# A change to a kernel

A Trainium2 kernel in Tile. Each change is traced through the code before it is run; then its result is given, and at the end why.

## The inputs

From the reference program:

~~~python
D_MODEL = 1024
BATCH = 1
SEQ = 512
DEPTH = 2
GRID_W = 64
CTX_LEN = 256
N_EVEN = (DEPTH + 1) // 2
N_ODD = DEPTH // 2
N_SUB = 3
N_MOD = 3 * N_SUB
D_FF = ((8 * D_MODEL // 3) + 255) // 256 * 256
FFN_RES = 0.5
LRU_WIDTH = D_MODEL // 2
LRU_BW = 64
LRU_BLOCKS = LRU_WIDTH // LRU_BW
LRU_C = 8.0
CONV_W = 4
WIN_HD = 64
WIN_HEADS = (D_MODEL // 2) // WIN_HD
WIN_KV = WIN_HEADS // 4
WIN_G = WIN_HEADS // WIN_KV
WINDOW = 128
GLB_HD = 128
GLB_HEADS = D_MODEL // GLB_HD
GLB_KV = GLB_HEADS // 4
GLB_G = GLB_HEADS // GLB_KV
Q_BLOCK = 128
ROPE_THETA = 10000.0
EPS = 1e-6
EVEN_SPLITS = (LRU_WIDTH, LRU_WIDTH, WIN_HEADS * WIN_HD, WIN_KV * WIN_HD, WIN_KV * WIN_HD)
ODD_SPLITS = (GLB_HEADS * GLB_HD, GLB_KV * GLB_HD, GLB_KV * GLB_HD)
EVEN_IN = sum(EVEN_SPLITS)
ODD_IN = sum(ODD_SPLITS)
EVEN_OUT = LRU_WIDTH + WIN_HEADS * WIN_HD
ODD_OUT = GLB_HEADS * GLB_HD
kernel_name = 'hybrid_dit_rglru_window_axial_block'
~~~

The reference program's inputs, by name, type and shape:

~~~text
x: float32 [1, 512, 1024]
c: float32 [1, 1024]
ctx: float32 [1, 256, 1024]
c_ctx: float32 [1024]
w_ada: float32 [2, 1024, 9216]
b_ada: float32 [2, 9216]
norm_pre: float32 [2, 3, 1024]
norm_post: float32 [2, 3, 1024]
ffn_w_gate: float32 [2, 2, 1024, 2816]
ffn_w_up: float32 [2, 2, 1024, 2816]
ffn_w_down: float32 [2, 2, 2816, 1024]
even_w_in: float32 [1, 1024, 1792]
even_conv_w: float32 [1, 4, 512]
even_conv_b: float32 [1, 512]
lru_w_a: float32 [1, 2, 8, 64, 64]
lru_b_a: float32 [1, 2, 512]
lru_w_x: float32 [1, 2, 8, 64, 64]
lru_b_x: float32 [1, 2, 512]
lru_lambda: float32 [1, 2, 512]
attn_sink: float32 [1, 8]
even_w_out: float32 [1, 1024, 1024]
odd_w_in: float32 [1, 1024, 1536]
odd_q_norm: float32 [1, 128]
odd_k_norm: float32 [1, 128]
odd_w_out: float32 [1, 1024, 1024]
~~~

## The kernel

This version passes the check below. Parts that the changes do not touch are left out, as marked.

~~~python
import numpy as np
import concourse.bass as bass
import concourse.tile as tile
from concourse import mybir
F32 = mybir.dt.float32
F32R = mybir.dt.float32r
AF = mybir.ActivationFunctionType
ALU = mybir.AluOpType
AX = mybir.AxisListType
P = 128
D = 1024
KD = D // P
T = 512
CTX = 256
DFF = 2816
NF = DFF // P
EPS = 1e-6
CH = 384
class Net:
    STAG = 4
    def __init__(self, tc, a, out, stop=99):
        self.tc, self.nc, self.a, self.out, self.stop = tc, tc.nc, a, out, stop
    def run(self):
        tc = self.tc
        with tc.tile_pool(name="sb", bufs=1) as sb, \
             tc.tile_pool(name="dr", bufs=1, space=bass.MemoryType.DRAM) as self.dp:
            self.cp = self.ws = self.up = self.bp = self.sb = sb
            self.pools, self.bg, self.later, self.rests = [], [], [], []
            self.pps = self.psum_pool("ps")
            self.psum_phase()
            self.consts()
            self.body()
            while self.pools:
                self.pools.pop().__exit__(None, None, None)
    def psum_pool(self, name):
        self.pools.append(self.tc.tile_pool(name=name, bufs=1, space=bass.MemoryType.PSUM, reuse_waits="tile"))
        return self.pools[-1].__enter__()
    def psum_phase(self, all=False):
        while len(self.pools) > (0 if all else 1):
            self.pools.pop().__exit__(None, None, None)
        self.nph = getattr(self, "nph", 0) + 1
        self.accs = 4 if all else 3
        self.pp = self.psum_pool(f"psum{self.nph}")
    def consts(self):
        nc, cp, a = self.nc, self.cp, self.a
        self.ident = cp.tile([P, P], F32, name="ident")
        nc.gpsimd.dma_start(self.ident, a["ident"])
        self.sc = cp.tile([P, KD, 32], F32, name="sc")
        nc.sync.dma_start(self.sc, a["cvec"])
        nc.scalar.activation(self.sc, self.sc, AF.Silu)
        self.mhalf = cp.tile([P, 8], F32, name="mhalf")
        nc.vector.memset(self.mhalf, -0.5)
        self.gpre = cp.tile([P, 6, KD], F32, name="gpre")
        nc.gpsimd.dma_start(self.gpre, a["gpre"])
        self.identr = cp.tile([P, P], F32R, name="identr")
# ... lines 56 to 58 left out
    def c3(self, shape, dt, name):
        return self.sb.tile(shape, dt, tag="c3", bufs=23, name=name)
    def late(self, ins):
        return self.tc.keep_in_program_order(ins)
    def ps(self, name):
        return self.pps.tile([P, 512], F32, tag="ps", bufs=2, name=name)
    def acc(self, name):
        return self.pp.tile([P, 1024], F32, tag="acc", bufs=self.accs, name=name)
    def ada(self, p):
        for _ in self.ada_steps(p):
            pass
    def tick(self, n=1):
        while n and self.bg:
            try:
                next(self.bg[0])
                n -= 1
            except StopIteration:
                self.bg.pop(0)
    def flush(self):
        self.tick(1 << 30)
    def ada_steps(self, p):
        nc, cp = self.nc, self.cp
        acc = self.adatile(f"ada{p}")
        for k in range(KD):
            raws = []
            for b in range(2):
                l, j = divmod(2 * p + b, 9)
                src, name = self.a["w_ada"][l, k * P:(k + 1) * P, j * D:(j + 1) * D], f"wa{p}_{k}{b}"
                if p > 2 or (p == 0 and k > 5):
                    for h in range(2):
                        if p == 0:
                            raws.append(self.c3([P, 512], F32, f"{name}{h}"))
                        else:
                            raws.append(self.ws.tile([P, 512], F32, tag=("whi", "wlo")[h], bufs=8, name=f"{name}{h}"))
# ... lines 93 to 96 left out
                t = self.spare.pop(0) if self.spare else self.ws.tile([P, D], F32, tag="raw", bufs=3, name=name)
# ... lines 98 to 105 left out
        adt = self.bp.tile([P, 2, 512], F32, tag="bu", bufs=2, name=f"adt{p}")
# ... lines 107 to 110 left out
        if any(k != 2 for k in kinds):
# ... lines 112 to 114 left out
            cols = cp.tile([P, 4, 2, 4], F32, name=f"cols{p}")
            nc.vector.tensor_copy(cols, tp.rearrange("p (q g w) -> p g w q", q=4, g=4)[:, :, 0:2, :])
            for b in range(2):
# ... lines 118 to 121 left out
                elif kinds[b] == 1:
                    gs = cp.tile([P, 2, 2, 4], F32, name=f"gs{i}")
# ... lines 124 to 128 left out
        for b in range(2):
# ... lines 130 to 135 left out
            gd = self.dp.tile([2, D], F32, name=f"gd{i}")
# ... lines 137 to 140 left out
    def load_gate(self, i, ctx=True):
        g = []
        for v in range(2 if ctx else 1):
            t = self.bp.tile([P, D], F32, tag=f"G{v}", name=f"G{i}_{v}")
            self.nc.gpsimd.dma_start(t, self.growd[i][v:v + 1, :].to_broadcast([P, D]))
            g.append(t)
        return g
    def raw(self, src, name):
        t = self.ws.tile([P, src.shape[-1]], F32, tag="raw", bufs=3, name=name)
        self.nc.sync.dma_start(t, src)
        return t
    def weights(self, src, name):
        raw = self.raw(src, name)
        n = src.shape[-1]
        return [self.split(raw[:, i:min(i + 512, n)], f"{name}_{i}") for i in range(0, n, 512)]
    def wtile(self, s, n, name):
        return self.ws.tile([P, n], F32R, tag="w" + s, bufs=8, name=name + s)
    def split(self, src, name):
        hi, lo = (self.wtile(s, src.shape[-1], name) for s in ("hi", "lo"))
        self.halves(hi, lo, src)
        return hi, lo
    def halves(self, hi, lo, src, eng=None):
        self.nc.scalar.activation(hi, src, AF.Copy)
        (eng or self.nc.vector).tensor_sub(lo, src, hi.bitcast(F32))
    def mm3(self, out, ah, al, bh, bl, first, last):
        mm = self.nc.tensor.matmul
        mm(out, lhsT=ah, rhs=bh, start=first, stop=False)
        mm(out, lhsT=ah, rhs=bl, start=False, stop=False)
        mm(out, lhsT=al, rhs=bh, start=False, stop=last)
    def rms_r(self, ss, n, name):
        nc = self.nc
        v = self.bp.tile([P, 1], F32, tag="tiny", bufs=12, name=name + "v")
        nc.vector.tensor_scalar(v, ss, 1.0 / n, EPS, op0=ALU.mult, op1=ALU.add)
        r = self.bp.tile([P, 1], F32, tag="tiny", bufs=12, name=name + "r")
        nc.gpsimd.tensor_tensor(r, v, self.mhalf[:, 0:1], op=ALU.pow)
        return r
    def new_u(self, nm, sizes=(CH, CH)):
        return [[self.up.tile([P, KD, n], F32R, tag=f"u{c}{s}", name=f"u{nm}_{c}{s}") for s in "hl"]
                for c, n in enumerate(sizes)]
    def make_u(self, x, z, t, i_shift, u, c, j, sums, name, early=None):
# ... lines 181 to 190 left out
        else:
            ut = bp.tile([P, KD, P], F32, tag="bu", bufs=2, name=name + "ut")
# ... lines 193 to 206 left out
    def junk(self, name):
        return self.bp.tile([P, D], F32, tag="junk", bufs=1, name=name + "q")
    def normed(self, x, z, name):
        nc = self.nc
        ss = self.bp.tile([P, 1], F32, tag="tiny", bufs=12, name=name + "ss")
        nc.scalar.activation(self.junk(name) if x is z else z, x, AF.Square, accum_out=ss)
        r = self.rms_r(ss, D, name)
        nc.gpsimd.tensor_scalar(z, x, r[:, 0:1], 1.0, op0=ALU.mult, op1=ALU.mult)
    def turned(self, tp, z, h):
        for q in range(4):
            k = 4 * h + q
            self.nc.tensor.transpose(tp[:, q * P:(q + 1) * P], z[:, k * P:(k + 1) * P], self.ident)
        return tp
    class Sums:
        def __init__(self, net, u, n, nm):
            self.net, self.u, self.n, self.nm = net, u, n, nm
            self.first, self.parts = {}, []
        def prepare(self):
            nc = self.net.nc
            for j in range(self.n // P):
                self.first[j] = [self.net.c3([P, 4, P], F32, f"b{h}{j}_{self.nm}") for h in range(2)]
                for h in range(2):
                    hi, lo = (x[:, 4 * h:4 * h + 4, j * P:(j + 1) * P].bitcast(F32) for x in self.u[0])
                    nc.gpsimd.tensor_add(self.first[j][h], hi, lo)
        def add(self, j, ut, z):
            nc = self.net.nc
            x1, x3 = (z[:, h * 512:(h + 1) * 512].rearrange("p (k n) -> p k n", k=4) for h in range(2))
            b11, b21 = self.first[j]
            b12, b22 = ut
            nc.vector.tensor_sub(x1, b12, b11)
            nc.gpsimd.tensor_sub(x3, b12, b22)
            nc.vector.tensor_sub(b11, b22, x1)
            nc.gpsimd.tensor_sub(b21, b21, b11)
            self.parts.append((j, (x1, b11, x3)))
        def most(self):
            self.tt = [[[self.net.c3([P, 2, self.n], F32R, f"t{i}{e}{q}_{self.nm}") for q in range(2)] for e in "hl"] for i in range(3)]
            for j, xs in self.parts:
                js = slice(j * P, (j + 1) * P)
                for (hi, lo), x in zip(self.tt, xs):
                    for q in range(2):
                        self.net.halves(hi[q][:, :, js], lo[q][:, :, js], x[:, 2 * q:2 * q + 2])
        def last(self):
            for j, (_, x) in self.first.items():
                self.net.halves(*(self.u[1][e][:, 0:4, j * P:(j + 1) * P] for e in range(2)), x)
    def boundary(self, t, y, g, xsrc, xdst, nxt, name):
        nc, bp = self.nc, self.bp
        g = g[1 if t < 2 else 0]
        y1 = bp.tile([P, D], F32, tag="by", bufs=3, name=name + "y")
        junk = self.junk(name)
        cut = [slice(0, 512), slice(512, D)]
        ss = bp.tile([P, 2], F32, tag="ss", bufs=6, name=name + "s")
# ... lines 258 to 263 left out
        def rest():
            x = bp.tile([P, D], F32, tag="bx", bufs=2, name=name + "x")
            nc.gpsimd.dma_start(x, xsrc(t))
            for c in cut if nxt is None else [slice(0, D)]:
                nc.vector.scalar_tensor_tensor(x[:, c], y1[:, c], r[:, 0:1], x[:, c], op0=ALU.mult, op1=ALU.add)
                if nxt is None:
                    nc.sync.dma_start(xdst(t)[:, c], x[:, c])
            if nxt is not None:
                nc.gpsimd.dma_start(xdst(t), x)
                self.make_u(x, y1, t, *nxt, name + "u")
        return rest
    def ffn(self, l, s, u, sums, tiles, gate, finish, hook=None, joint=False):
        nc = self.nc
        n = len(tiles[0]) * P
        hd = self.dp.tile([NF, P, 2 * n], F32, name=f"hd{l}{s}")
        h, w = {}, {}
        def weights(f):
            return [self.weights(self.a["wgu"][l, s, f, b], f"w{l}{s}{f}{b}") for b in range(2)]
        def products(f, c):
# ... lines 283 to 306 left out
        self.flush()
        g = self.load_gate(*gate)
        m = len(tiles[0])
        for c in range(1 if joint else 2):
            def lhs(k, c=c):
                t = self.c3([P, 2 * n if joint else n], F32, f"hr{l}{s}{c}_{k}")
                nc.sync.dma_start(t, hd[k] if joint else hd[k][:, c * n:(c + 1) * n])
                if not joint:
                    return self.hilo(t, f"hh{l}{s}{c}_{k}")
                hl = [self.c3([P, 2 * n], F32R, f"hh{l}{s}{e}_{k}") for e in "hl"]
                self.halves(*hl, t)
                return hl
            self.type2(f"d{l}{s}{c}", NF, lhs, 2 * m if joint else m,
                       lambda k: self.a["w_down"][l, s, k * P:(k + 1) * P, :],
                       lambda j, acc, c=c: finish(c + j // m, j % m, acc, g), hook=hook if c == 1 else None)
    def strassen(self, l, s, u, sums, n, hd, joint):
        nc = self.nc
# ... lines 324 to 327 left out
        def product(out, a, b, first):
            for k in range(4):
                ks = slice(k * P, (k + 1) * P)
                ah, al, bh, bl = a[0][:, ks], a[1][:, ks], b[0][k], b[1][k]
                mm = lambda x, y, **kw: nc.tensor.matmul(out, lhsT=x, rhs=y, skip_group_check=True, **kw)
                mm(ah, bh, start=first and k == 0, stop=False)
                mm(ah, bl, start=False, stop=False)
                mm(al, bh, start=False, stop=k == 3)
        def job(p, b, h):
# ... lines 337 to 347 left out
            y, z, x, y2 = (self.pp.tile([P, 512], F32, tag=t, bufs=2, name=f"{t}{i}{nm}")[:, 0:n]
                           for i, t in enumerate(("py", "pz", "px", "py")))
            self.tick()
            cp = [self.c3([P, 2, n], F32, f"cp{nm}{i}") for i in range(2)]
            def copy(i, src):
                t = cp[i // 2][:, i % 2]
                nc.scalar.activation(t, src, AF.Copy)
                return t
            def out(f, c, acc, t):
                hc = h[f][:, c * n:(c + 1) * n]
                nc.vector.tensor_add(t, acc, t)
                if b == 0:
                    nc.scalar.activation(hc, t, AF.Silu)
                else:
                    nc.vector.tensor_mul(hc, t, hc)
            product(x, a11, b11, True)
            u1 = copy(0, x)
            product(y, a12, b21, True)
            out(0, 0, y, u1)
            product(z, s1, t1, True)
            u5 = copy(1, z)
            product(x, s2, t2, False)
            u2 = copy(2, x)
            product(z, s4, b22, False)
            out(0, 1, z, u2)
            product(y2, a22, t4, True)
            u4 = copy(3, y2)
            product(x, s3, t3, False)
# ... lines 376 to 378 left out
        for p in range(1, NF // 2):
            h = [self.c3([P, 2 * n], F32, f"h{l}{s}_{2 * p + e}") for e in range(2)]
            for b in range(2):
                job(p, b, h)
# ... lines 383 to 385 left out
    def type2(self, nm, nk, lhs, nt, wsrc, finish, n=D, hook=None):
        nc = self.nc
        accs = [self.acc(f"{nm}a{j}") for j in range(nt)]
        last = []
        for k in range(nk):
            if k % 2 and self.later:
                self.later.pop(0)()
            if hook and k == nk // 2:
                hook()
            e = (k, self.weights(wsrc(k), f"{nm}w{k}"), lhs(k))
            self.rest()
            if k < nk - self.STAG:
                for j in range(nt):
                    self.t2mm(accs[j], e, j, nk, n)
            else:
                last.append(e)
        for j in range(nt):
            for half in [0, 512] if nt == 4 and j == 3 else [None]:
                for e in last:
                    self.t2mm(accs[j], e, j, nk, n, half)
            finish(j, accs[j])
    def rest(self):
        while self.rests:
            self.rests.pop(0)()
    def t2mm(self, acc, e, j, nk, n, half=None):
        mm = self.nc.tensor.matmul
        k, w, x = e
        js = slice(j * P, (j + 1) * P)
        for xi, ws in ((0, (0, 1)), (1, (0,))):
            for wi in ws:
                for h in range(0, n, 512) if half is None else [half]:
                    mm(acc[:, h:min(h + 512, n)], lhsT=x[xi][:, js], rhs=w[h // 512][wi], start=(k == 0 and xi == 0 and wi == 0),
                       stop=(k == nk - 1 and xi == 1))
    def type1(self, nm, src, nf, u, finish):
        for f0 in range(0, nf, 3):
            fs = range(f0, min(f0 + 3, nf))
            w = [self.weights(src(f), f"{nm}w{f}") for f in fs]
            self.rest()
            acc = [self.acc(f"{nm}a{f}") for f in fs]
            for c in range(2):
                for f in fs:
                    for k in range(KD):
                        ks = slice(k % 4 * P, (k % 4 + 1) * P)
                        wh, wl = w[f - f0][k // 4]
                        self.mm3(acc[f - f0][:, c * 512:c * 512 + CH], wh[:, ks], wl[:, ks],
                                 u[c][0][:, k, :], u[c][1][:, k, :], k == 0, k == KD - 1)
            for f in fs:
                finish(f, acc[f - f0])
    def hilo(self, src, name):
        n = src.shape[-1]
        t = self.c3([P, 2, n], F32R, name)
        self.nc.scalar.activation(t[:, 0], src, AF.Copy)
        self.nc.vector.tensor_sub(t[:, 1], src, t[:, 0].bitcast(F32))
        return t[:, 0], t[:, 1]
    def even_consts(self):
        nc, sb, a = self.nc, self.sb, self.a
        cw = sb.tile([P, 4, 5], F32, name="cw")
        self.late(nc.gpsimd.dma_start(cw, a["conv"]))
        gb = sb.tile([P, 16], F32, name="gb")
        self.late(nc.gpsimd.dma_start(gb, a["lrub"]))
        rope = self.c3([P, 2, 4, 64], F32, "rope")
        self.late(nc.gpsimd.dma_start(rope, a["rope_win"]))
        mask = self.c3([P, 2, P], F32, "mask")
        self.late(nc.gpsimd.dma_start(mask, a["mask"]))
        maskr = sb.tile([P, 2, P], F32R, name="maskr")
        nc.vector.tensor_copy(maskr, mask)
        sink = sb.tile([P, 8], F32, name="sink")
        self.late(nc.gpsimd.dma_start(sink, a["sink"].to_broadcast([P, 8])))
        nsink = sb.tile([P, 8], F32, name="nsink")
        nc.vector.tensor_scalar(nsink, sink, -1.0, None, op0=ALU.mult)
        self.ec = (cw, gb, rope, maskr, sink, nsink) + self.softplus8(a["lam"])
    def even(self, u, gate_i, finish):
        nc, sb, a = self.nc, self.sb, self.a
        cw, gb, rope, maskr, sink, nsink, nsp, psp = self.ec
        xc = []
        def conv(f, acc):
            xa = sb.tile([P, 774], F32, tag="by", bufs=3, name=f"xa{f}")
            for lo, hi in ((0, 2), (258, 261), (773, 774)):
                self.late(nc.gpsimd.memset(xa[:, lo:hi], 0.0))
            nc.scalar.activation(xa[:, 2:258], acc[:, 0:256], AF.Copy)
            nc.scalar.activation(xa[:, 261:389], acc[:, 256:384], AF.Copy)
            nc.scalar.activation(xa[:, 389:773], acc[:, 512:896], AF.Copy)
            x = self.c3([P, 768], F32, f"xc{f}")
            for t in range(4):
                for o, i, n in ((0, 0, 256), (256, 259, 512)):
                    if t == 0:
                        nc.vector.tensor_scalar(x[:, o:o + n], xa[:, i:i + n], cw[:, f, 0:1], cw[:, f, 4:5], op0=ALU.mult, op1=ALU.add)
                    else:
                        nc.vector.scalar_tensor_tensor(x[:, o:o + n], xa[:, i + t:i + t + n], cw[:, f, t:t + 1], x[:, o:o + n],
                                                       op0=ALU.mult, op1=ALU.add)
            xc.append(x)
        self.type1("xa", lambda f: a["wi1"][f], 4, u, conv)
        hs = [self.c3([P, 768], F32, f"hs{f}") for f in range(4)]
        def lru(f):
            gw = self.c3([P, 4, P], F32, f"gw{f}")
            self.late(nc.gpsimd.dma_start(gw, a["lruw"][f]))
            g = {}
            for d in range(2):
                for w in range(2):
                    acc = self.acc(f"lg{f}{d}{w}")
                    for c in range(2):
                        nc.tensor.matmul(acc[:, c * 512:c * 512 + CH], lhsT=gw[:, 2 * d + w, :],
                                         rhs=xc[f][:, c * CH:(c + 1) * CH], start=True, stop=True)
                    s = self.c3([P, 768], F32, f"lr{f}{d}{w}")
                    e = (d * 2 + w) * 4 + f
                    ins = nc.scalar.activation(s.rearrange("p (c n) -> p c n", c=2),
                                               acc.rearrange("p (c n) -> p c n", c=2)[:, :, 0:CH], AF.Sigmoid, bias=gb[:, e:e + 1])
                    if not g:
                        self.late(ins)
                    g[d, w] = s
            av, q = {}, {}
            for d in range(2):
                df = d * 4 + f
                av[d] = sb.tile([P, 768], F32, tag="bx", bufs=2, name=f"la{f}{d}")
                ins = nc.scalar.activation(av[d], g[d, 0], AF.Exp, scale=nsp[:, df:df + 1])
                if d == 0:
                    self.late(ins)
                nc.scalar.activation(g[d, 0], g[d, 0], AF.Tanh, scale=psp[:, df:df + 1])
                nc.gpsimd.tensor_mul(g[d, 1], g[d, 1], xc[f])
                q[d] = sb.tile([P, 768], F32, tag="by", bufs=3, name=f"lq{f}{d}")
                nc.vector.tensor_mul(q[d], av[d], av[d])
                nc.vector.scalar_tensor_tensor(g[d, 0], q[d], 1.0, g[d, 0], op0=ALU.add, op1=ALU.mult)
            for d in range(2):
                ins = nc.scalar.activation(g[d, 0], g[d, 0], AF.Sqrt)
                if d == 0:
                    self.late(ins)
                nc.vector.tensor_mul(g[d, 1], g[d, 1], g[d, 0])
            op = dict(op0=ALU.mult, op1=ALU.add)
            nc.vector.tensor_tensor_scan(hs[f], av[0], g[0, 1], 0.0, **op)
            rv = lambda x, lo, hi: x[:, lo:hi][:, ::-1]
            b, o = g[1, 1], q[1]
            nc.vector.tensor_tensor_scan(rv(o, 0, 256), rv(av[1], 0, 256), rv(b, 0, 256), 0.0, **op)
            nc.vector.tensor_tensor_scan(rv(o, 256, 768), rv(av[1], 256, 768), rv(b, 256, 768), o[:, 0:1], **op)
            nc.vector.tensor_add(hs[f], hs[f], o)
        ya = []
        def gate(f, acc):
            g = self.c3([P, 768], F32, f"ya{f}")
            nc.scalar.activation(g.rearrange("p (c n) -> p c n", c=2), acc.rearrange("p (c n) -> p c n", c=2)[:, :, 0:CH], AF.Copy)
            ya.append(g)
        for f in range(4):
            lru(f)
            self.type1(f"ga{f}", lambda _: a["wi1"][4 + f], 1, u, gate)
        kt = [[self.c3([P, 768], F32R, f"kt{s}{v}") for v in range(2)] for s in "hl"]
        qs, vs = {}, {}
        qst = {}
        def roped(src, t, name):
            nh = 10
            o = self.c3([P, nh * 64], F32, name)
            if t < 2:
                nc.scalar.activation(o, src, AF.Copy)
                return o
            t2 = self.c3([P, nh * 64], F32, name + "s")
            bc = lambda x: x.unsqueeze(1).to_broadcast([P, nh, x.shape[-1]])
            s3, o3 = src.rearrange("p (h d) -> p h d", h=nh), o.rearrange("p (h d) -> p h d", h=nh)
            t3 = t2.rearrange("p (h d) -> p h d", h=nh)
            nc.vector.tensor_mul(o3, s3, bc(rope[:, 0, t - 2, :]))
            nc.vector.tensor_mul(t3[:, :, 0::2], s3[:, :, 1::2], bc(rope[:, 1, t - 2, 0::2]))
            nc.vector.tensor_mul(t3[:, :, 1::2], s3[:, :, 0::2], bc(rope[:, 1, t - 2, 1::2]))
            nc.gpsimd.tensor_add(o, o, t2)
            return o
        def qkv(t, acc):
            qk = roped(acc[:, 0:640], t, f"qk{t}")
            q, k = qk[:, 0:512], qk[:, 512:640]
            qp = sb.tile([P, 8, 2, 64], F32R, tag="bu", bufs=2, name=f"qp{t}")
            q3 = q.rearrange("p (h d) -> p h d", h=8)
            nc.scalar.activation(qp[:, :, 0, :], q3, AF.Copy)
            nc.vector.tensor_sub(qp[:, :, 1, :], q3, qp[:, :, 0, :].bitcast(F32))
            kp = sb.tile([P, 2, 2, 2, 64], F32R, tag="bu", bufs=2, name=f"kp{t}")
# ... lines 554 to 558 left out
            if t % 3 == 0:
                qst["v"] = self.c3([P, 3, 2, 2, 64], F32R, f"vt{t}")
                qst["q"] = sb.tile([P, 3, 8, P], F32R, tag=("u0h", "u0l")[t // 3], name=f"qt{t}")
            vt = qst["v"][:, t % 3]
            v3 = acc[:, 640:768].rearrange("p (h d) -> p h d", h=2)
            nc.scalar.activation(vt[:, :, 0, :], v3, AF.Copy)
            nc.vector.tensor_sub(vt[:, :, 1, :], v3, vt[:, :, 0, :].bitcast(F32))
            vs[t] = vt
            qt = qst["q"][:, t % 3]
            for h in range(2):
                tp = self.ps(f"qT{t}{h}").bitcast(F32R)
                for e in range(4):
                    nc.tensor.transpose(tp[:, e * P:(e + 1) * P], qp[:, 4 * h + e], self.identr)
                nc.scalar.activation(qt[:, 4 * h:4 * h + 4, :], tp.bitcast(F32), AF.Copy)
            qs[t] = qt
            tp = self.ps(f"kT{t}").bitcast(F32R)
            for e in range(4):
                nc.tensor.transpose(tp[:, e * P:(e + 1) * P], kp[:, e // 2, e % 2], self.identr)
            for s in range(2):
                for h in range(2):
                    o = (2 * s + h) * P
                    nc.scalar.activation(kt[s][h][:, t * P:(t + 1) * P], tp[:, o:o + P].bitcast(F32), AF.Copy)
        def gelu():
            for f in range(4):
                self.late(nc.scalar.activation(ya[f], ya[f], AF.Gelu_apprx_tanh))
                nc.vector.tensor_mul(ya[f], ya[f], hs[f])
        for c in range(2):
            if c == 1:
                gelu()
            self.type2(f"qkv{c}", KD, lambda k: (u[c][0][:, k, :], u[c][1][:, k, :]), 3,
                       lambda k: a["even_w_in"][k * P:(k + 1) * P, D:], lambda j, acc: qkv(3 * c + j, acc), n=768)
        ott = sb.tile([P, 2, 4, CH], F32, tag="u1l", name="ott")
        self.ptb = [sb.tile([P, 3, 2, 512], F32R, tag="u1h", name="ptb"), 0]
        self.attention([self.win_group(t, kv, qs[t], kt, vs, sink, nsink, maskr,
                                       ott[:, t // 3, :, (t % 3) * P:(t % 3 + 1) * P]) for t in (0, 2, 3, 4, 1, 5) for kv in range(2)], 1)
        g = self.load_gate(*gate_i)
        for c in range(2):
            def lhs(k, c=c):
                src = ya[k][:, c * CH:(c + 1) * CH] if k < 4 else ott[:, c, k - 4, :]
                return self.hilo(src, f"oh{c}{k}")
            self.type2(f"eo{c}", KD, lhs, 3, lambda k: a["even_w_out"][k * P:(k + 1) * P, :],
                       lambda j, acc, c=c: finish(c, j, acc, g))
    def softplus8(self, src):
        nc, sb = self.nc, self.sb
        new = lambda n: sb.tile([P, 8], F32, name="sp" + n)
        lam, ab, e, pl, mx, nsp, psp = (new(n) for n in ("l", "a", "e", "p", "m", "n", "o"))
        self.late(nc.gpsimd.dma_start(lam, src))
        nc.vector.tensor_scalar(mx, lam, -1.0, 0.0, op0=ALU.mult, op1=ALU.max)
        nc.vector.scalar_tensor_tensor(ab, mx, 2.0, lam, op0=ALU.mult, op1=ALU.add)
# ... lines 608 to 612 left out
        nc.vector.tensor_mul(s2, s, s)
        self.late(nc.vector.memset(pl, 1.0 / 17))
        for n in (15, 13, 11, 9, 7, 5, 3, 1):
            nc.vector.tensor_mul(pl, pl, s2)
# ... lines 617 to 622 left out
    def pt(self, tp):
        b, n = self.ptb
        self.ptb[1] = (n + 1) % 3
        self.nc.scalar.activation(b[:, n, 0], tp, AF.Copy)
        self.nc.vector.tensor_sub(b[:, n, 1], tp, b[:, n, 0].bitcast(F32))
        return b[:, n, 0], b[:, n, 1]
    def attention(self, groups, lag):
        self.psum_phase()
        self.adatile = lambda name: self.pp.tile([P, 512], F32, tag="b", bufs=1, name=name)
        ahead = [lambda G=G, g=g: G.scores(g) for G in groups for g in range(4)]
        for _ in range(6):
            ahead.pop(0)()
        due = []
        def values():
            G, i, p = due.pop(0)
            if i == 0:
                G.begin()
            G.pv(i, p)
            if i == len(G.keys) - 1:
                G.end()
        for cur in groups:
            for e in range(max(4, len(cur.keys))):
                if ahead and e < 4:
                    ahead.pop(0)()
                if e < len(cur.keys):
                    due.append((cur, e, cur.turn(e)))
                if len(due) > lag:
                    values()
                if e in (0,2,3):
                    self.tick()
        while due:
            values()
        self.flush()
        self.psum_phase()
        self.adatile = self.ps
    def win_group(self, t, kv, q, kt, vs, sink, nsink, maskr, ot):
        nc, sb = self.nc, self.sb
        mm = nc.tensor.matmul
        n = t - 2
        keys = [0, 1] if t < 2 else [0, 1] + [2 + m for m in range(max(0, n - 1), min(3, n + 1) + 1)]
        nk = len(keys)
        runs = []
        for i, kk in enumerate(keys):
            if i % 4 and keys[i - 1] == kk - 1:
                runs[-1][2] += 1
            else:
                runs.append([i, kk, 1])
        mk = {}
        if t >= 2:
            mk = {keys.index(2 + n + e): (e + 1) // 2 for e in (-1, 1) if 0 <= n + e < 4}
        sm = sb.tile([P, 3, 4], F32, tag="sm", bufs=3, name=f"sm{t}{kv}")
# ... lines 674 to 677 left out
        G = Group()
        G.keys = keys
        def scores(g):
            h = kv * 4 + g
            s = net.pp.tile([P, 1024], F32, tag="s", bufs=2, name=f"s{t}{h}")
            for i, kk, ln in runs:
                o = s[:, i * P:(i + ln) * P]
                ms = [j for j in range(i, i + ln) if j in mk]
                mm(o, lhsT=q[:, h, :], rhs=kt[0][kv][:, kk * P:(kk + ln) * P], start=True, stop=False)
                mm(o, lhsT=q[:, h, :], rhs=kt[1][kv][:, kk * P:(kk + ln) * P], start=False, stop=not ms)
                for j in ms:
                    mm(s[:, j * P:(j + 1) * P], lhsT=net.identr, rhs=maskr[:, mk[j], :], start=False, stop=j == ms[-1])
            mx = sb.tile([P, 1], F32, tag="mx", bufs=4, name=f"mx{t}{h}")
            nc.vector.reduce_max(mx, s[:, 0:nk * P], axis=AX.X)
            nc.vector.tensor_scalar(nm[:, g:g + 1], mx, -0.125, nsink[:, h:h + 1], op0=ALU.mult, op1=ALU.min)
            pr = net.c3([P, 640], F32, f"p{t}{h}")
            nc.scalar.activation(pr[:, 0:nk * P], s[:, 0:nk * P], AF.Exp, scale=0.125, bias=nm[:, g:g + 1], accum_out=den[:, g:g + 1])
            nc.scalar.activation(es[:, g:g + 1], sink[:, h:h + 1], AF.Exp, bias=nm[:, g:g + 1])
            nc.vector.tensor_add(den[:, g:g + 1], den[:, g:g + 1], es[:, g:g + 1])
            nc.vector.reciprocal(den[:, g:g + 1], den[:, g:g + 1])
            nc.gpsimd.tensor_scalar(pr[:, 0:nk * P], pr[:, 0:nk * P], den[:, g:g + 1], 1.0, op0=ALU.mult, op1=ALU.mult)
            pt.append(pr)
        def begin():
            G.av = net.pp.tile([P, 512], F32, tag="av", bufs=1, name=f"av{t}{kv}")
        def turn(i):
            tp = net.ps(f"pT{t}{kv}{i}")
            for g in range(4):
                nc.tensor.transpose(tp[:, g * P:(g + 1) * P], pt[g][:, i * P:(i + 1) * P], net.ident)
            return net.pt(tp)
        def pv(i, p):
            ph, pl = p
            w = vs[keys[i]][:, kv].rearrange("p e d -> p (e d)")
            mm(G.av, lhsT=w, rhs=ph, start=(i == 0), stop=False)
            mm(G.av, lhsT=w, rhs=pl, start=False, stop=(i == nk - 1))
        def end():
            a4 = G.av.rearrange("p (g q) -> p g q", g=4)
            sh = sb.tile([P, 2, P], F32, tag="junk", bufs=1, name=f"sh{t}{kv}")
            for e in range(2):
                me, other = slice(64 * e, 64 * e + 64), slice(64 - 64 * e, 128 - 64 * e)
                nc.scalar.activation(sh[me], a4[other, e::2, :], AF.Copy)
                nc.vector.tensor_add(ot[me, 2 * kv:2 * kv + 2, :], a4[me, e::2, :], sh[me])
        G.scores, G.begin, G.turn, G.pv, G.end = scores, begin, turn, pv, end
        return G
    def odd_consts(self):
        nc, a = self.nc, self.a
        gains = self.c3([P, 4, P], F32, "gains")
        for i in range(4):
            self.late(nc.gpsimd.dma_start(gains[:, i, :], a["qkgain"][i:i + 1, :].to_broadcast([P, P])))
        tab = []
        for t in range(4):
            rope = self.c3([P, 2, P], F32, f"rope2{t}")
            self.late(nc.gpsimd.dma_start(rope, a["rope_glb"][t]))
            tb = self.c3([P, 2, 2, P], F32, f"tab{t}")
            for w in range(2):
                nc.gpsimd.tensor_mul(tb[:, w], rope, gains[:, 2 * w:2 * w + 2, :])
            tab.append(tb)
        self.oc = (gains, tab)
    def odd(self, u, gate_i, finish):
        nc, sb, a = self.nc, self.sb, self.a
        gains, tab = self.oc
        kt = [[self.c3([P, 768], F32R, f"okt{s}{v}") for v in range(2)] for s in "hl"]
        qs, vs, rq = {}, {}, {}
        qtt = []
        sc = 128 ** -0.5
        def rms(src, nh, name):
            sq = sb.tile([P, nh, P], F32, tag="bu", bufs=2, name=name + "q")
            nc.scalar.activation(sq, src, AF.Square)
            ss = sb.tile([P, nh], F32, tag=f"oss{nh}", bufs=2, name=name + "s")
            nc.vector.reduce_sum(ss, sq, axis=AX.X)
            nc.vector.tensor_scalar(ss, ss, 1.0 / P, EPS, op0=ALU.mult, op1=ALU.add)
            r = sb.tile([P, nh], F32, name=name + "r")
            nc.gpsimd.tensor_tensor(r, ss, self.mhalf[:, 0:nh], op=ALU.pow)
            return r
        def roped(s3, t, nh, w, name):
            o = sb.tile([P, nh, P], F32, tag="bx", bufs=2, name=name + "o")
            t2 = sb.tile([P, nh, P], F32, tag="by", bufs=3, name=name + "t")
            bc = lambda x: x.unsqueeze(1).to_broadcast([P, nh, x.shape[-1]])
            tb = tab[t - 2][:, w]
            nc.vector.tensor_mul(o, s3, bc(tb[:, 0, :]))
            nc.vector.tensor_mul(t2[:, :, 0::2], s3[:, :, 1::2], bc(tb[:, 1, 0::2]))
            nc.vector.tensor_mul(t2[:, :, 1::2], s3[:, :, 0::2], bc(tb[:, 1, 1::2]))
            nc.vector.tensor_add(o, o, t2)
            return o
        def kvf(t, acc):
            s3 = acc[:, 0:256].rearrange("p (h d) -> p h d", h=2)
            vs[t] = self.hilo(acc[:, 256:512], f"ov{t}")
            r = rms(s3, 2, f"ok{t}")
            if t < 2:
                o = sb.tile([P, 2, P], F32, tag="bx", bufs=2, name=f"ok{t}o")
                for h in range(2):
                    nc.vector.scalar_tensor_tensor(o[:, h, :], s3[:, h, :], r[:, h:h + 1], gains[:, 2, :], op0=ALU.mult, op1=ALU.mult)
            else:
                o = roped(s3, t, 2, 1, f"ok{t}")
                for h in range(2):
                    nc.vector.tensor_scalar(o[:, h, :], o[:, h, :], r[:, h:h + 1], None, op0=ALU.mult)
            tp = self.ps(f"okT{t}")
            for h in range(2):
                nc.tensor.transpose(tp[:, h * P:(h + 1) * P], o[:, h, :], self.ident)
            ks = slice(t * P, (t + 1) * P)
            for h in range(2):
                t3 = tp[:, h * P:(h + 1) * P]
                nc.scalar.activation(kt[0][h][:, ks], t3, AF.Copy)
                nc.vector.tensor_sub(kt[1][h][:, ks], t3, kt[0][h][:, ks].bitcast(F32))
        def qf(t, acc):
            s3 = acc.rearrange("p (h d) -> p h d", h=8)
            o = roped(s3, t, 8, 0, f"oq{t}")
            r = rms(s3, 8, f"oq{t}")
            rn = sb.tile([P, 2, 8], F32, name=f"orq{t}")
            for e in range(2):
                nc.vector.tensor_scalar(rn[:, e, :], r, (sc, -sc)[e], None, op0=ALU.mult)
            rq[t] = rn
            qt = []
            for s in range(2):
                i = 2 * (t - 2) + s
                if i % 3 == 0:
                    qtt.append(sb.tile([P, 3, 8, P], F32R, tag=("u0h", "u0l", "u1h")[i // 3], name=f"oqt{i}"))
                qt.append(qtt[i // 3][:, i % 3])
            for h in range(2):
                tp = self.ps(f"oqT{t}{h}")
                for e in range(4):
                    nc.tensor.transpose(tp[:, e * P:(e + 1) * P], o[:, 4 * h + e, :], self.ident)
                hs = slice(4 * h, 4 * h + 4)
                t3 = tp.rearrange("p (h n) -> p h n", h=4)
                nc.scalar.activation(qt[0][:, hs, :], t3, AF.Copy)
                nc.vector.tensor_sub(qt[1][:, hs, :], t3, qt[0][:, hs, :].bitcast(F32))
            qs[t] = qt
        for kind, c in ("kv", 0), ("kv", 1), ("q", 0), ("q", 1):
            x0 = 2 if kind == "q" and c == 0 else 0
            lhs = lambda k: (u[c][0][:, k, x0 * P:], u[c][1][:, k, x0 * P:])
            cols = slice(0, D) if kind == "q" else slice(D, D + 512)
            fin = qf if kind == "q" else kvf
            self.type2(f"o{kind}{c}", KD, lhs, 3 - x0, lambda k: a["odd_w_in"][k * P:(k + 1) * P, cols],
                       lambda j, acc: fin(3 * c + x0 + j, acc), n=cols.stop - cols.start)
        self.ptb = [sb.tile([P, 3, 2, 512], F32R, tag="u1l", name="optb"), 0]
        ots = [[self.c3([P, 2, 2 * P], F32, f"oot{c}{i}") for i in range(4)] for c in range(2)]
        self.attention([self.glb_group(t, kv, qs[t], rq[t], kt, vs, ots[(t - 2) // 2], t % 2) for t in range(2, 6) for kv in range(2)], 2)
        g = self.load_gate(*gate_i)
        for c in range(2):
            self.type2(f"oo{c}", KD, lambda k: self.hilo(ots[c][k // 2][:, k % 2, :], f"ooh{c}{k}"), 2,
                       lambda k: a["odd_w_out"][k * P:(k + 1) * P, :], lambda j, acc: finish(c, j, acc, g))
    def glb_group(self, t, kv, q, rn, kt, vs, ot, j):
        nc, sb = self.nc, self.sb
        den = sb.tile([P, 3, 4], F32, tag="sm", bufs=3, name=f"osm{t}{kv}")[:, 0]
        net, pt = self, []
        class Group:
            keys = list(range(6))
        G = Group()
        def scores(g):
            h = kv * 4 + g
            s = net.pp.tile([P, 1024], F32, tag="s", bufs=2, name=f"os{t}{h}")
            for c in range(2):
                ks = slice(c * CH, (c + 1) * CH)
                net.mm3(s[:, c * 512:c * 512 + CH], q[0][:, h, :], q[1][:, h, :], kt[0][kv][:, ks], kt[1][kv][:, ks], True, True)
            s3 = s.rearrange("p (c n) -> p c n", c=2)[:, :, 0:CH]
            mx = sb.tile([P, 1], F32, tag="mx", bufs=4, name=f"omx{t}{h}")
            nc.vector.reduce_max(mx, s3, axis=AX.XY)
            nm = sb.tile([P, 1], F32, tag="onm", bufs=4, name=f"onm{t}{h}")
            nc.vector.tensor_mul(nm, mx, rn[:, 1, h:h + 1])
            pr = net.c3([P, 768], F32, f"op{t}{h}")
            nc.scalar.activation(pr.rearrange("p (c n) -> p c n", c=2), s3, AF.Exp, scale=rn[:, 0, h:h + 1], bias=nm,
                                 accum_out=den[:, g:g + 1])
            nc.vector.reciprocal(den[:, g:g + 1], den[:, g:g + 1])
            nc.gpsimd.tensor_scalar(pr, pr, den[:, g:g + 1], 1.0, op0=ALU.mult, op1=ALU.mult)
            pt.append(pr)
        def begin():
            G.av = net.pp.tile([P, 512], F32, tag="av", bufs=1, name=f"oav{t}{kv}")
        def turn(i):
            tp = net.ps(f"opT{t}{kv}{i}")
            for g in range(4):
                nc.tensor.transpose(tp[:, g * P:(g + 1) * P], pt[g][:, i * P:(i + 1) * P], net.ident)
            return net.pt(tp)
        def pv(i, p):
            ph, pl = p
            vh, vl = (v[:, kv * P:(kv + 1) * P] for v in vs[i])
            net.mm3(G.av, vh, vl, ph, pl, i == 0, i == 5)
        def end():
            a3 = G.av.rearrange("p (g q) -> p g q", g=4)
            for i in range(2):
                nc.scalar.activation(ot[2 * kv + i][:, :, j * P:(j + 1) * P], a3[:, 2 * i:2 * i + 2, :], AF.Copy)
        G.scores, G.begin, G.turn, G.pv, G.end = scores, begin, turn, pv, end
        return G
    def body(self):
        nc = self.nc
        tiles = [[0, 1, 2], [3, 4, 5]]
        a = self.a
        src0 = lambda t: a["ctx"][t * P:(t + 1) * P, :] if t < 2 else a["x"][(t - 2) * P:(t - 1) * P, :]
        self.spare = [self.sb.tile([P, D], F32, tag=t, bufs=b, name=f"spare{t}{i}") for t, b in (("bx", 2), ("bu", 2), ("G0", 1), ("G1", 1))
                       for i in range(b)]
        u = self.new_u("0")
        sums = self.Sums(self, u, CH, "0")
        mod = self.ada_steps(0)
        for _ in range(3):
            next(mod)
        zs = [self.bp.tile([P, D], F32, tag="by", bufs=3, name=f"z0_{t}") for t in range(3)]
        zt = [self.acc(f"zt{t}") for t in range(3)]
        for t in range(3):
            self.late(nc.sync.dma_start(zs[t], src0(t)))
        for t in range(3):
            self.normed(zs[t], zs[t], f"i{t}")
            for h in range(2):
                self.turned(zt[t][:, h * 512:(h + 1) * 512], zs[t], h)
        for _ in mod:
            pass
        for t in range(3):
            sums.first[t] = [self.c3([P, 4, P], F32, f"i{t}ut{h}") for h in range(2)]
            self.make_u(None, None, t, 0, u, 0, t, sums, f"i{t}", (zt[t], sums.first[t]))
        def second(t):
            z = self.bp.tile([P, D], F32, tag="by" if t == 2 else "bx", bufs=3 if t == 2 else 2, name=f"z0_{t + 3}")
            self.late(nc.sync.dma_start(z, src0(t + 3)))
            self.make_u(z, z, t + 3, 0, u, 1, t, sums, f"i{t + 3}")
        self.rests += [lambda t=t: second(t) for t in range(3)]
        xsrc = src0
        l1 = [[2, 3], [4, 5]]
        tl = [tiles, tiles, tiles, tiles, l1, l1]
        need = {0: (1, 2), 1: (3, 4, 5, 6), 2: (), 3: (), 4: (7, 8), 5: ()}
        for s in range(6):
            l, sub = divmod(s, 3)
            self.bg += [self.ada_steps(p) for p in need[s]]
            gate = (9 * l + 3 * sub + 2, s < 4)
            if s == 5 or s == self.stop:
                un, sn = None, None
                dst = (lambda t: self.out[t * P:(t + 1) * P, :]) if self.stop < 5 else (lambda t: self.out[(t - 2) * P:(t - 1) * P, :])
            else:
                un = self.new_u(f"{s + 1}", (CH, CH) if s < 4 else (256, 256))
                sn = self.Sums(self, un, un[0][0].shape[-1], f"{s + 1}") if s not in (0, 3) else None
                xd = self.dp.tile([6 * P, D], F32, name=f"xd{s}")
                dst = lambda t, xd=xd: xd[t * P:(t + 1) * P, :]
            def fin(c, j, acc, g, s=s, un=un, sn=sn, xsrc=xsrc, dst=dst):
                t = tl[s][c][j]
                nxt = None
                if un is not None:
                    c2, j2 = next((c2, m.index(t)) for c2, m in enumerate(tl[s + 1]) if t in m) if s != 3 else divmod(t, 3)
                    nxt = (9 * ((s + 1) // 3) + 3 * ((s + 1) % 3), un, c2, j2, sn)
                rest = self.boundary(t, acc, g, xsrc, dst, nxt, f"b{s}_{t}")
                self.later.append(rest) if c == 0 and un is not None else rest()
                if sn is not None and (c, j) == (0, len(tl[s][0]) - 1):
                    self.later.append(sn.prepare)
            if sub == 1:
                (self.even if l == 0 else self.odd)(u, gate, fin)
            else:
                self.ffn(l, sub // 2, u, sums, tl[s], gate, fin, {0: self.even_consts, 3: self.odd_consts}.get(s), s == 5)
            u, sums, xsrc = un, sn, dst
            if s == self.stop:
                return
def lay(i):
# ... lines 923 to 948 left out
    f["w_down"] = i["ffn_w_down"]
    f["wi1"] = i["even_w_in"][0, :, 0:D].reshape(KD, P, KD, P).transpose(2, 1, 0, 3).reshape(KD, P, D)
    f["even_w_in"] = i["even_w_in"][0]
    f["even_w_out"] = i["even_w_out"][0]
# ... lines 953 to 956 left out
    for d in range(2):
        for w, n in enumerate(("lru_w_a", "lru_w_x")):
            for b in range(8):
                o = 64 * (b % 2)
                lw[b // 2, o:o + 64, d, w, o:o + 64] = i[n][0, d, b]
    f["lruw"] = lw.reshape(4, P, 4, P)
    f["lrub"] = np.stack([i["lru_b_a"][0], i["lru_b_x"][0]], 1).reshape(16, P).T
    f["lam"] = i["lru_lambda"][0].reshape(8, P).T
# ... lines 965 to 978 left out
def kernel(**inputs):
# ... lines 980 to 983 left out
    for name, a in lay({k: np.asarray(v) for k, v in inputs.items()}).items():
        arrays[f"in_{name}_dram"] = a
        args[name] = nc.dram_tensor(f"in_{name}_dram", a.shape, mybir.dt.from_np(a.dtype), kind="ExternalInput").ap()
    out = nc.dram_tensor("out_0_dram", (T, D), F32, kind="ExternalOutput").ap()
# ... lines 988 to 992 left out
~~~

## The check

Each version is built for the chip and then run in the instruction-level simulator with its race detector on. The run must end, and the outputs must be finite and agree with the reference within bounds. A version can fail by a data race, a semaphore race, a deadlock, NaN or inf, wrong values, a read of memory that it has not written, or a refusal by the build. The simulator fills memory that was never written with NaN and refuses most reads of bytes that still belong to an earlier tile. Tile gives a tile its slot at its first write; tiles of one tag take their slots in the order in which the code first writes them, while other ready work may be reordered; a deadlock over slots is found when the kernel is built.

## Change 1, to the kernel above

~~~diff
--- before.py
+++ after.py
@@ -741,9 +741,9 @@
         sc = 128 ** -0.5
         def rms(src, nh, name):
             sq = sb.tile([P, nh, P], F32, tag="bu", bufs=2, name=name + "q")
-            nc.scalar.activation(sq, src, AF.Square)
             ss = sb.tile([P, nh], F32, tag=f"oss{nh}", bufs=2, name=name + "s")
-            nc.vector.reduce_sum(ss, sq, axis=AX.X)
+            for h in range(nh):
+                nc.scalar.activation(sq[:, h], src[:, h], AF.Square, accum_out=ss[:, h:h + 1])
             nc.vector.tensor_scalar(ss, ss, 1.0 / P, EPS, op0=ALU.mult, op1=ALU.add)
             r = sb.tile([P, nh], F32, name=name + "r")
             nc.gpsimd.tensor_tensor(r, ss, self.mhalf[:, 0:nh], op=ALU.pow)
@@ -788,9 +788,9 @@
             rq[t] = rn
             qt = []
             for s in range(2):
-                i = 2 * (t - 2) + s
+                i = (2 * (t - 3) if t > 2 else 6) + s
                 if i % 3 == 0:
-                    qtt.append(sb.tile([P, 3, 8, P], F32R, tag=("u0h", "u0l", "u1h")[i // 3], name=f"oqt{i}"))
+                    qtt.append(sb.tile([P, 3, 8, P], F32R, tag=("u1h", "u1l", "u0h")[i // 3], name=f"oqt{i}"))
                 qt.append(qtt[i // 3][:, i % 3])
             for h in range(2):
                 tp = self.ps(f"oqT{t}{h}")
@@ -801,16 +801,16 @@
                 nc.scalar.activation(qt[0][:, hs, :], t3, AF.Copy)
                 nc.vector.tensor_sub(qt[1][:, hs, :], t3, qt[0][:, hs, :].bitcast(F32))
             qs[t] = qt
-        for kind, c in ("kv", 0), ("kv", 1), ("q", 0), ("q", 1):
+        for kind, c in ("kv", 0), ("kv", 1), ("q", 1), ("q", 0):
             x0 = 2 if kind == "q" and c == 0 else 0
             lhs = lambda k: (u[c][0][:, k, x0 * P:], u[c][1][:, k, x0 * P:])
             cols = slice(0, D) if kind == "q" else slice(D, D + 512)
             fin = qf if kind == "q" else kvf
             self.type2(f"o{kind}{c}", KD, lhs, 3 - x0, lambda k: a["odd_w_in"][k * P:(k + 1) * P, cols],
                        lambda j, acc: fin(3 * c + x0 + j, acc), n=cols.stop - cols.start)
-        self.ptb = [sb.tile([P, 3, 2, 512], F32R, tag="u1l", name="optb"), 0]
+        self.ptb = [sb.tile([P, 3, 2, 512], F32R, tag="u0l", name="optb"), 0]
         ots = [[self.c3([P, 2, 2 * P], F32, f"oot{c}{i}") for i in range(4)] for c in range(2)]
-        self.attention([self.glb_group(t, kv, qs[t], rq[t], kt, vs, ots[(t - 2) // 2], t % 2) for t in range(2, 6) for kv in range(2)], 2)
+        self.attention([self.glb_group(t, kv, qs[t], rq[t], kt, vs, ots[(t - 2) // 2], t % 2) for t in (3, 4, 5, 2) for kv in range(2)], 2)
         g = self.load_gate(*gate_i)
         for c in range(2):
             self.type2(f"oo{c}", KD, lambda k: self.hilo(ots[c][k // 2][:, k % 2, :], f"ooh{c}{k}"), 2,
~~~

### Trace

1. The hunks in order.
 - `rms`: one Square plus `reduce_sum` becomes `nh` Squares, each with an accumulator output into `ss[:, h:h + 1]`. Tags `bu` and `oss{nh}`.
 - `qf`: the slot index `i` is renumbered, and the tags for `qtt` become `u1h`, `u1l`, `u0h`.
 - Loop order: `("q", 1)` now runs before `("q", 0)`.
 - `optb` moves from tag `u1l` to `u0l`.
 - Attention groups run for t = 3, 4, 5, 2. This touches `ots` and `c3` (23 buffers).

2. `rms`. For `nh` = 2 or 8, `src[:, h]` is `[P, 128]` in PSUM and `sq[:, h]` is `[P, 128]` in SBUF. ScalarE may read PSUM, and ACTIVATE can give an accumulator output that sums fp32 results along the free dimension (the Trainium skill, "ScalarE activation tables: per-element evaluation and per-set limits"). Columns h = 0 to `nh`-1 of `ss` are all written before the `tensor_scalar` reads them. Tile orders that ScalarE to VectorE dependency. The sum is the same quantity, so the removed reduction leaves nothing unwritten.

3. Renumbering.
 - t=3 gives i=0,1; t=4 gives 2,3; t=5 gives 4,5; t=2 gives 6,7.
 - The q order is c=1 (t=3,4,5), then c=0 with `x0`=2 (t=2). Appends occur at i=0, 3, 6 in that order, so `qtt[i // 3]` always exists.
 - Every `[P,3,8,128]` fp32 tile is 12288 bytes per partition. `u` with `CH` = 384 is 8*384*4 = 12288, and `optb` is 3*2*512*4 = 12288. The sizes match.

4. Does q tile 0 in `u1h` overwrite `u[1][0]` while it is read? `finish(0)` of `oq1` writes it, while the last four k of j=1 and j=2 still read `u[1][0]` afterwards in the code. The new tile receives its slot only once the old one is released, so no overwrite happens. Could that wait be circular? The remaining matmuls need `accs[1]`, `accs[2]`, already taken at k=0, and eight `whi` plus eight `wlo` tiles (4 k, 2 pieces each), all written before the j loop. None depends on `qf(3)`, so they are ready work that may move ahead. `even` exercises this too: `qt0` in `u0h` is written in `qkv(0)` while j=1,2 remain, and `kT0` even needs a third `ps` slot. `u1l` at i=3 has the same structure, with only j=2 outstanding.

5. `u0h` at i=6 is written after the single j of `oq0`, when all of `u[0]` has been read. `optb` in `u0l` is first written in `attention`, later still. The next stage's `u5` tiles are first written after attention, so they wait only for finished readers.

6. `ots` addressing: t=3 writes half 1 of `ots[0]`, t=4 and t=5 halves 0 and 1 of `ots[1]`, t=2 half 0 of `ots[0]`. All halves are written before `hilo` reads them, and `qs[t]`, `rq[t]` are keyed by t. Values stay right.

7. Does the changed group order alter how many `c3` slots are live? Fixed tenants in attention: `kt` 4 tiles, `vs` 6 tiles, together 10. `gains` and `tab` have had their last reader. Each score adds one `pr`; each `end()` may first-write two `ots` tiles. Six scores run first, then one more per e<4. With lag 2, the end of group G falls in group G+1 at e=1: pending entries reach 3 at e=2 of the first group, and two stay behind. By that point 6 + 4(G+1) + 2 = 4G+12 scores have been issued.

8. Live `pr` tiles at that point are those of group G+1 (four, turns 2 to 5 outstanding) and 4G+8 to 4G+11 (four), so 8.

9. Old order.
 - G=0: 10+8+2 = 20. G=1: 22. G=2,3 add no `ots` tile (t=3 reuses `ots[0]`).
 - G=4: 28 scores are issued, which include 24 to 27, the last group with kv=0. The two `kt[..][0]` tiles are then released: 8+8+6 = 22.
 - G=5: all 32 scores are issued and all of `kt` is free: 6+8+8 = 22.
 The limit of 23 holds each time.

10. New order: groups are (3,0), (3,1), (4,0), (4,1), (5,0), (5,1), (2,0), (2,1). G=0: 20. G=1: 22. G=2 is (4,0) and first-writes `ots[1][0]` and `ots[1][1]`. Scores issued are 20 of 32, so no `kt` tile is free: 10+8+4 = 22, the first `ots` write takes slot 23, and the second needs a 24th.

11. Can a slot come free first?
 - The `pr` tiles 12 to 15 of group 3 need the transposes of `turn(5)`. `turn(2)` can finish, because `ptb` index 2 was freed by `pv(5)` of group 2.
 - `turn(3)` copies into `ptb` index 0, which `pv(0)` of group 3 must read first. That `pv` first-writes the next `av` tile (`bufs=1`), held until both activations in `end()` of group 2 have read it.
 - The transposes of turns 3 and 4 can fill the two `ps` slots, but turn 5 needs a third.
 - `pr` 16 to 19 need later turns. `kt` is needed by scores 20 to 31, `vs` by later `pv`, and `ots` by the output projection.
 - Delaying `pr` 18 or 19 behind `ots[1][1]` is not possible, since their first writes stand earlier in the code under the same tag.
 The wait is a closed circle: `ots[1][1]` slot, `pr` release, turn 5, `ps` slot, `ptb` copy, `pv(0)`, `av`, `end()`, `ots[1][1]` slot.

12. Do left-out lines matter? The `ada` steps run in attention use `b`, `whi`/`wlo` and `bu` in the printed lines; a hidden `c3` use could only raise the count. The printed `glb_group` and `attention` carry the whole cycle.

13. Weighing: addressing, accumulator sums and the u-tag moves close. The forecast rests on `c3`: bringing t=4 forward makes the first pair of `ots[1]` tiles live while every `kt` tile is needed, 24 tiles against 23 slots. A slot deadlock should be found when the kernel is built.

Verdict before the run: it deadlocks (chance of passing: 10 in 100).

### Result

The version deadlocked.

~~~text
DeadlockException: Deadlock detected!
Tile b4_4x_21673 (needed by I-21674, InstDMACopy from kernel.py::266) is waiting for a slot of tag 'bx' of pool 'sb' (bufs=2); all of that tag's slots are held by b4_2x_21434, b4_3x_21518.
Tile oot11_19949 (needed by I-20603, InstActivation from kernel.py::856) is waiting for a slot of tag 'c3' of pool 'sb' (bufs=23); all of that tag's slots are held by okth0_19050, okth1_19051, oktl0_19052, oktl1_19053, oot00_19944, oot01_19945, oot02_19946, oot03_19947, oot10_19948, op44_20281, op45_20319, op46_20376, op47_20413, op50_20440, op51_20478, op52_20551, op53_20588, ov0_19153, ov1_19185, ov2_19217, ov3_19341, ov4_19378, ov5_19415.
Tile oav41_20626 (needed by I-20627, InstMatmult from kernel.py::167) is waiting for a slot of tag 'av' of pool 'psum10' (bufs=1); all of that tag's slots are held by oav40_20451.
Tile opT415_20689 (needed by I-20690, InstMatmult from kernel.py::847) is waiting for a slot of tag 'ps' of pool 'ps' (bufs=2); all of that tag's slots are held by opT413_20657, opT414_20679.
Tile os56_20699 (needed by I-20700, InstMatmult from kernel.py::167) is waiting for a slot of tag 's' of pool 'psum10' (bufs=2); all of that tag's slots are held by os54_20604, os55_20642.
Tile oo0w4_0hi_21285 (needed by I-21287, InstActivation from kernel.py::163) is waiting for a slot of tag 'whi' of pool 'sb' (bufs=8); all of that tag's slots are held by oo0w0_0hi_21185, oo0w0_512hi_21189, oo0w1_0hi_21210, oo0w1_512hi_21214, oo0w2_0hi_21235, oo0w2_512hi_21239, oo0w3_0hi_21260, oo0w3_512hi_21264.
Tile oo0w7_21322 (needed by I-21323, InstDMACopy from kernel.py::150) is waiting for a slot of tag 'raw' of pool 'sb' (bufs=3); all of that tag's slots are held by oo0w4_21283, oo0w5_21296, oo0w6_21309.
Tile G17_0_24883 (needed by I-24884, InstDMACopy from kernel.py::145) is waiting for a slot of tag 'G0' of pool 'sb' (bufs=1); all of that tag's slots are held by G14_0_21179.
[cut]
~~~

## Trying a fix

Steps 10 and 11 found it: `oot11` needs slot 24 of `c3`, all 23 held by 4 `okt`, 5 `oot`, 8 `op`, 6 `ov`; `oav41`, behind `oav40`, and `opT415` close the circle. Order `(3, 4, 5, 2)` is at fault; pairing 3 with 2 delays `ots[1]`.

~~~diff
--- before.py
+++ after.py
@@ -811,5 +811,5 @@
         self.ptb = [sb.tile([P, 3, 2, 512], F32R, tag="u0l", name="optb"), 0]
         ots = [[self.c3([P, 2, 2 * P], F32, f"oot{c}{i}") for i in range(4)] for c in range(2)]
-        self.attention([self.glb_group(t, kv, qs[t], rq[t], kt, vs, ots[(t - 2) // 2], t % 2) for t in (3, 4, 5, 2) for kv in range(2)], 2)
+        self.attention([self.glb_group(t, kv, qs[t], rq[t], kt, vs, ots[(t - 2) // 2], t % 2) for t in (3, 2, 4, 5) for kv in range(2)], 2)
         g = self.load_gate(*gate_i)
         for c in range(2):
~~~

Groups 2 and 3 reuse `ots[0]`. The first `ots[1]` pair comes in group 4, after 28 scores, when both kv=0 `kt` tiles can go: 8+8+6 = 22; group 5 again gives 22, within 23. `qs[2]` exists before attention, and `u0l` has lost its readers. The remaining risk is a fault in the moved `u` tags or accumulated squares that the build stop hid; the printed lines show none. Chance of passing: 90 in 100.

The patched version passed the check.

The run confirms that the order `(3, 2, 4, 5)` fits 23 `c3` slots and passes the check, though it did not run on a chip. The patch cures the fault and adds no instruction and no slot. It gives up only t=2 as the last attention group; the projection order, the moved `u` tags and the accumulated squares stay. They passed together, so none is proven alone.

## Why change 1 failed

A tile takes its slot at its first write, and first writes of one tag keep code order, as the section on the check states. So the two `ots` tiles that an `end()` first-writes must fit beside all the earlier tiles of that tag that later code still reads and that cannot be released without that very write. Before the change, `range(2, 6)` protected these lines: the first pair of `ots[1]` came at group 4, after the last scores for kv=0, when two `kt` tiles could go.

On a chip. The build stops while the instructions are being ordered, so no program exists and nothing reaches a chip.

The trace in hindsight. The forecast was right. Step 10 decided it, and step 11 closed the circle; the message's holder list agrees with both. Step 12 set the hidden lines aside, and that list settles the doubt for `c3`. The patched version puts t=4 back at index 4, where step 9 counts 22, and it passed. The failing version never ran, so it did not test what the trace says of the changed `rms` sums; the patched version ran with these and the moved `u` tags and passed.

To carry over. When a change reorders groups that share one slot tag, recount the live tiles at each group's first output write, noting which long-lived inputs later groups still need. If the count passes `bufs`, follow whether any holder can be released without that very write.
